# A change to a kernel

A Trainium2 kernel in raw Bass. Each change is traced through the code before it is run; then its result is given, and at the end why.

## The inputs

From the reference program:

~~~python
D_MODEL = 1024
BATCH = 1
SEQ = 2048
DEPTH = 1
DEC_BATCH = 8
DEC_SEQ = 16
PAST_LEN = 512
CHUNK = 64
D_MIX = D_MODEL
D_A = D_MIX // 2
G_A = 4
C_A = D_A // G_A
GMLP_BLOCK = 128
D_B = D_MIX - D_A
H_B = 4
DK = D_B // H_B
DV = DK
CONV_W = 4
D_QKV = 3 * D_B
DN_CHUNK = 64
D_FF = -(-8 * D_MODEL // (3 * 256)) * 256
D_IN = 2 * D_A + 4 * D_B + 2 * H_B
EPS = 1e-6
kernel_name = "hymba_gmlp_gated_deltanet_stream_step"
_drawn_inputs = setup_inputs
def setup_inputs(seed: int = 0) -> dict:
    key = jax.random.key(seed)
    ks = jax.random.split(key, 24)
    def nrm(k, shape, s):
        return jax.random.normal(k, shape, jnp.float32) * s
    dt = jnp.exp(jax.random.uniform(ks[7], (DEPTH, H_B), jnp.float32, math.log(1e-3), math.log(1e-1)))
    return {
        "x_prompt": nrm(ks[0], (BATCH, SEQ, D_MODEL), 1.0),
        "x_sample": nrm(ks[1], (DEC_BATCH, DEC_SEQ, D_MODEL), 1.0),
        "state_gdn": nrm(ks[2], (DEPTH, DEC_BATCH, H_B, DK, DV), 0.3),
        "state_conv": nrm(ks[3], (DEPTH, DEC_BATCH, CONV_W - 1, D_QKV), 1.0),
        "w_in": nrm(ks[4], (DEPTH, D_MODEL, D_IN), D_MODEL ** -0.5),
        "conv_w": nrm(ks[5], (DEPTH, CONV_W, D_QKV), CONV_W ** -0.5),
        "a_log": jnp.log(jax.random.uniform(ks[6], (DEPTH, H_B), jnp.float32, 1.0, 16.0)),
        "dt_bias": dt + jnp.log(-jnp.expm1(-dt)),
        "gdn_norm": 1.0 + nrm(ks[8], (DEPTH, DV), 0.05),
        "gmlp_ws": nrm(ks[9], (DEPTH, G_A, GMLP_BLOCK, GMLP_BLOCK), GMLP_BLOCK ** -0.5),
        "gmlp_bs": 1.0 + nrm(ks[10], (DEPTH, G_A, GMLP_BLOCK), 0.05),
        "gmlp_norm": 1.0 + nrm(ks[11], (DEPTH, D_A), 0.05),
        "w_o": nrm(ks[12], (DEPTH, D_MIX, D_MODEL), D_MIX ** -0.5),
        "norm1": 1.0 + nrm(ks[13], (DEPTH, D_MODEL), 0.05),
        "norm2": 1.0 + nrm(ks[14], (DEPTH, D_MODEL), 0.05),
        "w_gate": nrm(ks[15], (DEPTH, D_MODEL, D_FF), D_MODEL ** -0.5),
        "w_up": nrm(ks[16], (DEPTH, D_MODEL, D_FF), D_MODEL ** -0.5),
        "w_down": nrm(ks[17], (DEPTH, D_FF, D_MODEL), D_FF ** -0.5),
        "final_norm": 1.0 + nrm(ks[18], (D_MODEL,), 0.05),
    }
def setup_inputs(seed=0):
    import zlib
    import numpy as np
    out = dict(_drawn_inputs(seed))
    spreads = {}
    factors = {'gdn_norm': 3.014, 'gmlp_bs': 3.867}
    for name, (base, spread) in spreads.items():
        noise = np.random.default_rng([zlib.crc32(name.encode()), seed]).standard_normal(out[name].shape)
        drawn = base * np.exp(spread * noise) if base else spread * noise
        out[name] = __import__('jax').numpy.asarray(drawn.astype(out[name].dtype))
    for name, factor in factors.items():
        out[name] = (out[name] * factor).astype(out[name].dtype)
    return out
~~~

## The kernel

This version passes the check below. Parts that the changes do not touch are left out, as marked.

~~~python
import math
from contextlib import ExitStack
import concourse.bass as bass
from concourse import mybir
P = 128
D_MODEL = 1024
SEQ = 2048
DEC_BATCH, DEC_SEQ = 8, 16
CHUNK = 64
D_A = 512
G_A = 4
C_A = D_A // G_A
# ... lines 13 to 22 left out
        (D_A, 2 * D_A), (2 * D_A + 3 * D_B, 2 * D_A + 4 * D_B + 2 * H_B), (0, D_A)]
CUT_OF = {"q": 0, "k": 1, "v": 2, "va": 3, "z": 4, "ba": 4, "u": 5}
# ... lines 25 to 31 stand in the diff
F32R = mybir.dt.float32r
def mix_setup(nc, ctx, w_in_sb):
    def sb(name, shape, dt=F32):
        return ctx.enter_context(nc.sbuf_tensor(name, shape, dt))
    return dict(
        w_in=w_in_sb,
        ident=sb("ident", [P, P]),
        ones=sb("ones", [P, P]),
        upto=sb("upto", [P, P]),
        after=sb("after", [P, P]),
# ... lines 42 to 50 left out
def mix_phase(nc, sh, a, sample):
    TILES = 1 if sample else a["x"].shape[0]
    KC = D_MODEL // P
# ... lines 54 to 59 left out
    with nc.cleanup_on_exit(), ExitStack() as ctx:
        def sb(name, shape, dt=F32):
            return ctx.enter_context(nc.sbuf_tensor(name + tag, shape, dt))
        def sem(name):
            return nc.alloc_semaphore(name=name + tag)
        CIN = 12 * B * (CONV_W - 1 + C)
        xf = sb("xf", [P, D_MODEL])
        staging = sb("staging", [P, max(CIN + 4 * P + D_MODEL, H_B * B * P if sample else 0)])
        cin = staging[:, 0:CIN].rearrange("p (c b r) -> p c b r", c=12, b=B)
        conv = staging[:, CIN:CIN + 4 * P].rearrange("p (c i) -> p c i", c=4)
# ... lines 70 to 114 left out
        ssum = sb("ssum_m", [P, 1])
# ... lines 116 to 128 left out
        def bank(name):
            return ctx.enter_context(nc.psum_tensor(name + tag, [P, 512], F32))
# ... lines 131 to 168 left out
        def past(eng, semaphore, count):
            if not (isinstance(count, int) and count <= 0):
                eng.wait_ge(semaphore, count)
# ... lines 172 to 181 left out
        def _(sp):
# ... lines 183 to 218 left out
            def tile(m, ahead):
# ... lines 220 to 225 left out
                dst = a["y"][m] if isinstance(m, int) else a["y"][bass.ds(m, 1)].rearrange("a p n -> (a p) n")
# ... lines 227 to 514 left out
        def _(dve):
            def front(m):
                dve.wait_ge(s["rstd_ready"], m + 1)
                dve.tensor_scalar(h[:], xf[:], rstd[:, 0:1], None, ALU.mult).then_inc(s["h_ready"], 1)
# ... lines 519 to 554 left out
                    last = dve.tensor_tensor(g_upto[:, i], over_heads(sh["upto"][:]), wide(g_parts[:, i]), ALU.mult)
# ... lines 556 to 584 left out
                dve.tensor_tensor(decay[:], decay[:], over_heads(sh["upto"][:]), ALU.mult).then_inc(s["decay_ready"], 1)
# ... lines 586 to 610 left out
                dve.tensor_tensor(XT[:], XT[:], over_heads(sh["ident"][:]), ALU.add).then_inc(s["xt_ready"], 1)
# ... lines 612 to 636 left out
            def gmlp(m):
                dve.wait_ge(s["sa_pe"], m + 1)
                past(dve, s["ya_ready"], m)
                dve.tensor_tensor(ya[:], heads[3], bs[:], ALU.add).then_inc(s["ya_bias"], 1)
                dve.wait_ge(s["ya_bias"], m + 1)
                dve.wait_ge(s["u_done"], m + 1)
                dve.tensor_tensor(ya[:], ya[:], u[:], ALU.mult).then_inc(s["ya_mul"], 1)
# ... lines 644 to 807 left out
        def _(pe):
# ... lines 809 to 957 left out
            def gmlp(m):
                pe.wait_ge(s["va_done"], m + 1)
                pe.wait_ge(s["attn_ready"], m + 1)
                for c in range(G_A):
                    last = pe.matmul(heads[3][:, c], va[:, c * C_A:(c + 1) * C_A], wsT[:, c], start=True, stop=True)
                last.then_inc(s["sa_pe"], 1)
# ... lines 964 to 1042 left out
            def tile(m, par, project, fronts):
                ahead = (m + 1, 1 - par)
# ... lines 1045 to 1146 left out
MACRO = 4
EARLY = 20
RING_W = 3
def prompt_buffers(region):
    KC = D_MODEL // P
    flat = region[:].rearrange("p c n -> p (c n)")
    taken, views = 0, {}
    for name, shape, axes in (
# ... lines 1155 to 1166 stand in the diff
            ("LX", (LEVELS_OF[P], H_B, P), "p (a b c) -> p a b c"),
            ("kq_eb", (2, H_B, P), "p (a b c) -> p a b c"),
# ... lines 1169 to 1177 left out
def prompt_phase(nc, sh, region, a):
    TILES = a["x"].shape[0]
    KC = D_MODEL // P
    W = H_B * P
    NT = MACRO * P
    MACROS = TILES // MACRO
    LV = LEVELS_OF[P]
    NI = len(ORDER)
    SLOT = NI
    ITEMS = MACROS * NI
    DONE = TILES - MACRO
    ALL = ITEMS + 2 * DONE
    FRESH = [j * NI for j in range(MACROS + 1)] + [ITEMS + DONE]
# ... lines 1191 to 1200 left out
    def nth(n):
        if n >= ITEMS:
            return (n - ITEMS) % DONE
        return sum(1 for i in range(n) if kind(i) == kind(n))
# ... lines 1205 to 1207 left out
    with nc.cleanup_on_exit(), ExitStack() as ctx:
        def sb(name, shape, dt=F32):
            return ctx.enter_context(nc.sbuf_tensor(name + "_p", shape, dt))
        def sem(name):
            return nc.alloc_semaphore(name=name + "_p")
        bufs = prompt_buffers(region)
        hraw, wraw, cin, conv, plain, ba, xf, h = (
            bufs[x] for x in ("hraw", "wraw", "cin", "conv", "plain", "ba", "xf", "h"))
        rc, yT, lt, LXs, kq_eb, v_rows, k_dec = (bufs[x] for x in ("rc", "yT", "lt", "LX", "kq_eb", "v_rows", "k_dec"))
        hT_hi = sb("hT_hi", [P, KC, NT], F32R)
        hT_lo = sb("hT_lo", [P, KC, NT], F32R)
        w_hi = sb("w_hi", [P, RING_W, KC, P], F32R)
        w_lo = sb("w_lo", [P, RING_W, KC, P], F32R)
        rows_of = [xf, conv.rearrange("p a b -> p (a b)")]
        ssum = sb("ssum", [P, 1])
        rstd = sb("rstd", [P, 1])
        halo = sb("halo", [P, 12, CONV_W - 1])
        z = sb("z", [P, H_B, P])
# ... lines 1226 to 1258 left out
        def bank(name):
            return ctx.enter_context(nc.psum_tensor(name + "_p", [P, 512], F32))
# ... lines 1261 to 1287 left out
        half_stored = [sem(f"half_stored{i}") for i in range(2)]
        row_loaded = [sem(f"row_loaded{i}") for i in range(2)]
        row_stored = [sem(f"row_stored{i}") for i in range(2)]
        h2_stored = [sem(f"h2_stored{i}") for i in range(2)]
        def past(eng, semaphore, count):
            if count > 0:
                eng.wait_ge(semaphore, count)
# ... lines 1295 to 1306 left out
            def upto(t, stop):
                while done[0] < (t + MACRO) * SLOT + stop:
                    quarter(done[0] // 4, done[0] % 4)
                    done[0] += 1
# ... lines 1311 to 1315 left out
        def _(sp):
# ... lines 1317 to 1326 left out
            def store_stream(n):
                j = n // NI
                x = STREAMS.index(ORDER[n % NI])
                dst = a["rec"][j * MACRO:(j + 1) * MACRO, :, x * P:(x + 1) * P].rearrange("t p i -> p t i")
# ... lines 1331 to 1340 left out
            def load_rows(n):
                m, ring = nth(n), nth(n) % 2
                if kind(n) == "first":
                    if m < 2:
                        sp.wait_ge(plain_stored[ring], stored_by(MACROS - 1, ("z",), "plain", ring))
                    else:
                        sp.wait_ge(half_stored[ring], 16 * (m // 2))
                    sp.dma_start(plain[:, ring], a["x"][m][:, 0:HC]).then_inc(half_loaded[ring], 16)
                else:
                    sp.wait_ge(half_stored[ring], 16 * (DONE // 2))
                    if m >= 2:
                        sp.wait_ge(row_stored[ring], 16 * (m // 2))
                        sp.wait_ge(s["h_ready"], TILES + m - 1)
                    else:
                        sp.wait_ge(conv_stored[ring], stored_by(MACROS - 1, ("k", "q", "v"), "conv", ring))
                        sp.wait_ge(conv_stored[1 - ring], stored_by(MACROS - 1, ("k", "q", "v"), "conv", 1 - ring))
                        sp.wait_ge(s["h_ready"], TILES)
                    sp.dma_start(rows_of[ring][:, 0:HC], a["x1"][m][:, 0:HC]).then_inc(row_loaded[ring], 16)
                    sp.dma_start(rows_of[ring][:, HC:], a["x"][m][:, HC:]).then_inc(row_loaded[ring], 16)
            def store_rows(n):
                m, ring = nth(n), nth(n) % 2
                if kind(n) == "first":
                    sp.wait_ge(s["first_added"], m + 1)
                    sp.dma_start(a["x1"][m][:, 0:HC], plain[:, ring]).then_inc(half_stored[ring], 16)
                else:
                    sp.wait_ge(s["second_added"], m + 1)
                    sp.dma_start(a["x1"][m][:, HC:], rows_of[ring][:, HC:]).then_inc(row_stored[ring], 16)
            def store_h2(i, n):
                m = nth(n)
                sp.wait_ge(s["h2_ready"], 2 * m + i + 1)
                sp.dma_start(a["h2t"][m][:, i * HC:(i + 1) * HC], cin[:, i, 0:HC]).then_inc(h2_stored[i], 16)
            def quarter(n, part):
                if part == 0:
                    load_weights(n + 3)
                    if n in (ITEMS - NI + 1, ITEMS + 1):
                        load_wo(0 if n < ITEMS else 1)
                    if ITEMS <= n < ALL:
                        load_rows(n)
# ... lines 1379 to 1388 stand in the diff
                    if 2 <= n <= ITEMS + 1 and kind(n - 2) == "conv":
                        store_stream(n - 2)
            upto = paced(quarter)
            def load_x(m):
                past(sp, s["h_ready"], m)
                sp.dma_start(xf[:], a["x"][m]).then_inc(s["x_loaded"], 16)
            def load_streams(t):
                j = t // MACRO
                for ring in range(2):
                    sp.wait_ge(conv_stored[ring], stored_by(j, ("k", "q", "v"), "conv", ring))
                    sp.wait_ge(plain_stored[ring], stored_by(j, ("va", "u"), "plain", ring))
# ... lines 1400 to 1402 left out
            def load_z(t):
                for ring in range(2):
                    sp.wait_ge(plain_stored[ring], stored_by(t // MACRO, ("z",), "plain", ring))
# ... lines 1406 to 1427 left out
            sp.dma_start(xf[:], a["x"][0]).then_inc(s["x_loaded"], 16)
# ... lines 1429 to 1436 left out
            for t in range(-MACRO, TILES):
                slot(t)
                if t == TILES - MACRO:
                    with nc.allow_non_contiguous_dma(reason="three rows of 1536 once"):
                        sp.wait_ge(s["halo_out"], 12 * MACROS)
                        for x, lo in (("k", D_B), ("q", 0), ("v", 2 * D_B)):
                            at = "kqv".index(x) * 4
# ... lines 1444 to 1462 stand in the diff
            sp.wait_ge(s["rows_stored"], 16 * 12)
# ... lines 1464 to 1488 left out
        def _(act):
# ... lines 1490 to 1507 left out
            def keep_item(n):
# ... lines 1509 to 1514 left out
                elif kind(n) == "ba":
                    past(act, s["ba_turned"], n // NI)
                    act.activation(ba, pr[n % 2][:], ACT.Copy).then_inc(s["ba_ready"], 1)
                else:
                    past(act, plain_stored[ring], 16 * (nth(n) // 2))
                    act.activation(plain[:, ring], pr[n % 2][:], ACT.Copy).then_inc(s["plain_ready"], 1)
            def quarter(n, part):
# ... lines 1522 to 1527 left out
                if part == 2 and 1 <= n <= ITEMS:
                    keep_item(n - 1)
                if part == 3 and ITEMS + DONE < n <= ALL:
                    act.wait_ge(s["second_added"], nth(n - 1) + 1)
                    front(TILES + nth(n - 1), rows_of[nth(n - 1) % 2])
            upto = paced(quarter)
            def front(m, rows):
                if m < TILES:
                    act.wait_ge(s["x_loaded"], 16 * (m + 1))
                past(act, s["h_turned"], 2 * m)
                act.activation(h[:], rows[:], ACT.Square, accum_out=ssum[:]).then_inc(s["squared"], 1)
                act.wait_ge(s["squared"], m + 1)
                act.activation(rstd[:], ssum[:], ACT.Ln, bias=sh["eps"][:], scale=1.0 / D_MODEL).then_inc(s["ln_x"], 1)
                act.wait_ge(s["ln_x"], m + 1)
                act.activation(rstd[:], rstd[:], ACT.Exp, scale=-0.5).then_inc(s["rstd_ready"], 1)
            def gates_raw(j):
# ... lines 1544 to 1565 left out
            def rsqrt(src, count, ln_sem, ready, t, scale, bias):
                act.wait_ge(count, t + 1)
                act.activation(r[:], src, ACT.Ln, bias=bias, scale=scale).then_inc(ln_sem, 1)
# ... lines 1569 to 1622 left out
            def output_squares(t):
# ... lines 1624 to 1626 left out
                act.activation(sq_o[:], heads[2], ACT.Square).then_inc(s["sq_o_ready"], 1)
# ... lines 1628 to 1630 left out
            def slot(t):
# ... lines 1632 to 1645 left out
                if fronted(t) is not None:
                    upto(t, 9)
                    front(fronted(t), xf)
                if t >= 0:
                    for l in range(LV):
# ... lines 1651 to 1659 stand in the diff
                    scale_delta(t)
                    upto(t, 23)
# ... lines 1662 to 1665 left out
                upto(t, SLOT)
# ... lines 1667 to 1681 left out
            for m in range(MACRO):
                front(m, xf)
                if m == 1:
                    split_weights(1)
            for part in range(4):
# ... lines 1687 to 1693 stand in the diff
                if n < ALL:
                    dve.wait_ge(s["w_hi_ready"], n + 1)
                    dve.tensor_tensor(w_lo[:, n % RING_W], wraw[:, n % 2], w_hi[:, n % RING_W].bitcast(F32), ALU.subtract)\
                       .then_inc(s["w_lo_ready"], 1)
            def split_h(j, part):
                for k in (2 * part, 2 * part + 1):
                    dve.wait_ge(s["hT_hi_ready"], j * KC + k + 1)
                    dve.tensor_tensor(hT_lo[:, k], hraw[:, k], hT_hi[:, k].bitcast(F32), ALU.subtract)\
                       .then_inc(s["hT_lo_ready"], 1)
# ... lines 1703 to 1712 left out
            def conv_tap(n, i):
# ... lines 1714 to 1717 left out
                src = cin[:, ring, i:i + NT]
                if i == 0:
                    dve.wait_ge(s["halo_in"], m + 1)
                    past(dve, conv_stored[ring], 16 * (m // 2))
                    dve.tensor_scalar(conv[:, ring], src, w, None, ALU.mult).then_inc(s["tapped"], 1)
# ... lines 1723 to 1726 left out
            def quarter(n, part):
                if part > 0 and n + 1 in FRESH:
                    split_h(FRESH.index(n + 1), part - 1)
                if part == 0 and n in FRESH[1:]:
                    split_h(FRESH.index(n), 3)
                if part == 1:
                    split_weights(n + 2)
                if part == 3:
                    if 1 <= n <= ITEMS and kind(n - 1) == "conv":
                        conv_halo(n - 1)
                        conv_tap(n - 1, 0)
                elif 2 <= n <= ITEMS + 1 and kind(n - 2) == "conv":
# ... lines 1739 to 1751 stand in the diff
                if kind(n) == "first":
                    dve.wait_ge(half_loaded[ring], 16 * (m // 2 + 1))
                    dve.tensor_tensor(plain[:, ring], pr[n % 2][:], plain[:, ring], ALU.add).then_inc(s["first_added"], 1)
                else:
                    dve.wait_ge(row_loaded[ring], 32 * (m // 2 + 1))
                    own = rows_of[ring][:, HC:]
                    dve.tensor_tensor(own, pr[n % 2][:], own, ALU.add).then_inc(s["second_added"], 1)
            def h2_columns(i, m):
                dve.wait_ge(s["h_turned"], 2 * (TILES + m) + i + 1)
                past(dve, h2_stored[i], 16 * m)
                dve.tensor_tensor(cin[:, i, 0:HC].rearrange("p (c i) -> p c i", i=P), gs_cols,
                                  sh["cols"][:, COL_N2 + 4 * i:COL_N2 + 4 * i + 4].rearrange("p (c a) -> p c a", a=1)
                                  .to_broadcast([P, 4, P]), ALU.mult).then_inc(s["h2_ready"], 1)
            upto = paced(quarter)
            def scale_rows(m, rows):
                dve.wait_ge(s["rstd_ready"], m + 1)
                dve.tensor_scalar(h[:], rows[:], rstd[:, 0:1], None, ALU.mult).then_inc(s["h_ready"], 1)
            def h_columns(i, m):
                dve.wait_ge(s["h_turned"], 2 * m + i + 1)
                past(dve, s["hT_lo_ready"], KC * (m // MACRO))
                dve.tensor_tensor(hraw[:, 4 * i:4 * i + 4, (m % MACRO) * P:(m % MACRO + 1) * P], gs_cols,
                                  sh["cols"][:, 4 * i:4 * i + 4].rearrange("p (c a) -> p c a", a=1)
                                  .to_broadcast([P, 4, P]), ALU.mult).then_inc(s["hraw_ready"], 1)
            def per_tile(x):
                return x.rearrange("p (a h) -> p a h", a=1).to_broadcast([P, MACRO, H_B])
# ... lines 1777 to 1803 left out
                    last = dve.tensor_tensor(g_upto[:, i], over_heads(sh["upto"][:]), wide, ALU.mult)
# ... lines 1805 to 1807 left out
                dve.tensor_tensor(decay[:], decay[:], over_heads(sh["upto"][:]), ALU.mult).then_inc(s["decay_ready"], 1)
# ... lines 1809 to 1832 left out
                dve.tensor_tensor(XT[:], XT[:], over_heads(sh["ident"][:]), ALU.add).then_inc(s["xt_ready"], 1)
# ... lines 1834 to 1861 left out
            def gmlp(t):
                dve.wait_ge(s["sa_pe"], t + 1)
                past(dve, s["y_ready"], t)
                dve.tensor_tensor(ya[:], heads[3], bs[:], ALU.add).then_inc(s["ya_bias"], 1)
                dve.wait_ge(s["ya_bias"], t + 1)
                dve.wait_ge(s["u_ready"], t + 1)
                dve.tensor_tensor(ya[:], ya[:], rc[:, t % 2, 16:20], ALU.mult).then_inc(s["ya_mul"], 1)
# ... lines 1869 to 1898 left out
            def slot(t):
                j = (t + MACRO) // MACRO
                if t >= 0:
# ... lines 1902 to 1904 left out
                    products(t)
# ... lines 1906 to 1913 stand in the diff
                if fronted(t) is not None:
                    upto(t, 9)
                    scale_rows(fronted(t), xf)
                if t >= 0:
                    rest(t)
                for l in range(LV):
                    upto(t, 11 + 2 * l)
# ... lines 1921 to 1928 stand in the diff
                    if l == 4 and 0 <= t + 1 < TILES:
# ... lines 1930 to 1935 left out
                upto(t, SLOT)
# ... lines 1937 to 1958 left out
            for part in range(4):
# ... lines 1960 to 1966 stand in the diff
                pe.matmul(out, w_h, x_h, start=start, stop=False)
# ... lines 1968 to 1977 stand in the diff
                    pe.wait_ge(s["w_lo_ready"], n + 1)
                    if n >= 2:
                        what = {"conv": "kept", "ba": "ba_ready", "plain": "plain_ready", "first": "first_added",
                                "second": "second_added"}[kind(n - 2)]
                        pe.wait_ge(s[what], nth(n - 2) + 1)
                w = n % RING_W
                for k in (2 * part, 2 * part + 1):
                    if n in FRESH:
                        pe.wait_ge(s["hT_lo_ready"], KC * FRESH.index(n) + k + 1)
# ... lines 1987 to 1994 left out
            def turn_h2(i, m):
                pe.wait_ge(s["h_ready"], TILES + m + 1)
                pe.wait_ge(s["va_ready"], turned["va"])
                past(pe, s["h2_ready"], turned["h2"])
                for k in range(4 * i, 4 * i + 4):
                    last = pe.transpose(gs[:, (k % 4) * P:(k % 4 + 1) * P], h[:, k * P:(k + 1) * P], sh["ident"][:])
                last.then_inc(s["h_turned"], 1)
                turned["h2"] += 1
# ... lines 2003 to 2073 left out
            def gmlp(t):
                pe.wait_ge(s["va_ready"], t + 1)
                pe.wait_ge(s["attn_ready"], t + 1)
                for c in range(G_A):
                    last = pe.matmul(heads[3][:, c], va[:, c], wsT[:, c], start=True, stop=True)
                last.then_inc(s["sa_pe"], 1)
# ... lines 2080 to 2142 left out
            def slot(t):
# ... lines 2144 to 2152 left out
                if (t + MACRO) % MACRO == 1 and j < MACROS:
                    upto(t, 6)
# ... lines 2155 to 2161 stand in the diff
                for l in range(LV):
                    upto(t, 9 + 2 * l)
                    if t >= 0:
                        level_lx(l, t)
                        if l == 0:
                            keys_state(t)
# ... lines 2168 to 2174 stand in the diff
                upto(t, 21)
                if t >= 0:
# ... lines 2177 to 2194 left out
            for c in range(G_A):
                last = pe.transpose(heads[0][:, c], ws_in[:, c], sh["ident"][:])
            last.then_inc(s["ws_turned"], 1)
# ... lines 2198 to 2215 stand in the diff
            ("gate_act", (2, GROUP * P // 2), "p (a b) -> p a b"),
            ("act", (2, GROUP * P // 2), "p (a b) -> p a b"),
            ("ident", (P,), None)):
# ... lines 2219 to 2225 left out
def quarter_loads(wraw, w_o, q):
    KC, QC = D_MODEL // P, D_MODEL // QUARTERS
# ... lines 2228 to 2237 stand in the diff
    TILES = len(x_tiles)
    KC = D_MODEL // P
    FC = w_gate.shape[1] // P
    BLOCKS = FC // PER
    QC = D_MODEL // QUARTERS
    NH = D_MODEL // 512
    groups = [(g, min(GROUP, TILES - g)) for g in range(0, TILES, GROUP)]
    mixed_in = [g >= done for g, _ in groups]
    wg_dram = w_gate.rearrange("(c p) f -> p c f", p=P)
    wu_dram = w_up.rearrange("(c p) f -> p c f", p=P)
    wd_dram = w_down.rearrange("(c p) n -> p c n", p=P)
    with nc.cleanup_on_exit(), ExitStack() as ctx:
        def sb(name, shape, dt=F32):
            return ctx.enter_context(nc.sbuf_tensor(name, shape, dt))
        def sem(name):
            return nc.alloc_semaphore(name=name)
        acc, h2, y_out, squares, mraw, h2s = (bufs[x] for x in ("acc", "h2", "y_out", "squares", "mraw", "h2s"))
        wraw, wdraw, gate_act, act, fnorm, ident = (bufs[x] for x in ("wraw", "wdraw", "gate_act", "act", "fnorm", "ident"))
# ... lines 2256 to 2263 left out
        norm2_in = sb("norm2_in", [KC, P])
        norm2 = sb("norm2", [P, KC])
        eps = sb("eps_b", [P, 1])
        ssum = sb("ssum", [P, GROUP])
# ... lines 2268 to 2274 left out
        down_ps = [ctx.enter_context(nc.psum_tensor(f"down_ps{i}", [P, NH, 512], F32)) for i in range(2)]
        wo_ps = gate_ps + up_ps
        setup_loaded = sem("setup_loaded_b")
        zeroed = sem("zeroed_b")
        ident_ready = sem("ident_ready_b")
        norm2_turned = sem("norm2_turned")
        norm2_ready = sem("norm2_ready")
        x_loaded = [sem(f"x_loaded_b{t}") for t in range(GROUP)]
        m_loaded = [sem(f"m_loaded{i}") for i in range(2)]
# ... lines 2284 to 2287 left out
        squared = sem("squared_b")
# ... lines 2289 to 2295 left out
        w_loaded = [sem(f"w_loaded{c}") for c in range(PER)]
# ... lines 2297 to 2308 left out
        added = [sem(f"added{t}") for t in range(GROUP)]
# ... lines 2310 to 2315 left out
        def blocks_of(t, gi):
            return BLOCKS * sum(1 for _, n in groups[:gi] if t < n)
        def last_in(t, n):
            return n - 1 - (n - 1 - t) % 2
# ... lines 2320 to 2325 left out
        def _(sp):
            def load_quarter(q, m):
                c = q % PER
                sp.wait_ge(w_lo_ready[c], m) if m > 0 else None
                for dst, src in quarter_loads(wraw, w_o, q):
                    sp.dma_start(dst, src).then_inc(w_loaded[c], 16)
            def load_columns(b, gi):
                m = b + gi * BLOCKS
                for c in range(PER):
                    sp.wait_ge(w_lo_ready[c], uses(m, gi))
                    cols = bass.ds((b * PER + c) * P, P)
                    sp.dma_start(wraw[:, c, 0], wg_dram[:, :, cols]).then_inc(w_loaded[c], 16)
                    sp.dma_start(wraw[:, c, 1], wu_dram[:, :, cols]).then_inc(w_loaded[c], 16)
            def load_rows(b, gi):
                m = b + gi * BLOCKS
                if not (isinstance(m, int) and m == 0):
                    sp.wait_ge(wd_lo_ready, m)
                sp.dma_start(wdraw[:], wd_dram[:, bass.ds(b * PER, PER), :]).then_inc(wd_loaded, 16)
            def load_mixed(k):
# ... lines 2345 to 2363 stand in the diff
                with sp.Fori(1, BLOCKS) as b:
                    load_columns(b, gi)
                    load_rows(b, gi)
                n_next = groups[gi + 1][1] if gi + 1 < len(groups) else 0
# ... lines 2368 to 2376 left out
                for t in range(n + 1):
                    if 2 <= t + 2 < n_next:
                        load_mixed(g + n + t + 2)
                    if t > 0:
                        sp.wait_ge(y_ready, g + t)
                        sp.dma_start(y_tiles[g + t - 1], y_out[:, (g + t - 1) % 2]).then_inc(y_stored[(g + t - 1) % 2], 16)
                        if t - 1 < n_next:
                            sp.dma_start(acc[:, t - 1, :], x_tiles[g + n + t - 1]).then_inc(x_loaded[t - 1], 16)
# ... lines 2385 to 2481 left out
        def _(dve):
# ... lines 2483 to 2527 left out
            def add_quarter(q, t, gi, g, n):
                if q == 0:
                    dve.wait_ge(x_loaded[t], 16 * (gi + 1))
# ... lines 2531 to 2534 left out
            def scale_tile(t, k):
# ... lines 2536 to 2538 left out
                dve.tensor_scalar(h2[:, t % 2], acc[:, t, :], rstd[:, t:t + 1], None, ALU.mult).then_inc(h2_ready, 1)
# ... lines 2540 to 2553 left out
                split_mixed(0, t)
# ... lines 2555 to 2567 stand in the diff
                        split_columns(q % PER, quarter_uses(gi) + 1 + q // PER)
                    for t in range(n + 3):
# ... lines 2570 to 2579 left out
                block_of(0, gi, n, True)
                with dve.Fori(1, BLOCKS - 1) as b:
# ... lines 2582 to 2587 stand in the diff
                    if t < n_next:
                        split_mixed(g + n, t)
                    if t == n and n_next:
                        split_columns(1, uses((gi + 1) * BLOCKS, gi))
                    if t > 0:
# ... lines 2593 to 2596 left out
                        dve.scalar_tensor_tensor(out=y_out[:, k % 2], in0=acc[:, t - 1, :], scalar=frstd[:, t - 1:t],
                                                 in1=fnorm[:], op0=ALU.mult, op1=ALU.mult).then_inc(y_ready, 1)
        @block.tensor
        def _(pe):
# ... lines 2601 to 2604 left out
            def past(semaphore, count):
                if not (isinstance(count, int) and count == 0):
                    pe.wait_ge(semaphore, count)
            def hidden(c, h, m, half, between=None):
                cols = slice(h * half, (h + 1) * half)
                before = (PER - 1, m) if c == 0 else (c - 1, m + 1)
# ... lines 2611 to 2657 left out
            def wo_product(q, t, g, gi, n):
# ... lines 2659 to 2663 left out
                elif gi > 0:
                    pe.wait_ge((silu_done if i < 2 else act_ready)[PER - 1][i % 2], gi * BLOCKS)
# ... lines 2666 to 2672 left out
            def turn(t, g, gi):
                pe.wait_ge(h2_ready, g + t + 1)
                if t >= 2:
                    pe.wait_ge(h2s_ready, g + t - 1)
# ... lines 2677 to 2691 stand in the diff
                            wo_product(q, t, g, gi, n)
# ... lines 2693 to 2700 stand in the diff
def stream_step(nc, t, outs, scratch, streams, rows1, h2_tiles):
    y_prompt, y_sample, gdn_prompt, conv_prompt, gdn_sample, conv_sample, v_sample = outs
# ... lines 2703 to 2710 left out
    w_o = t["w_o"][0]
    with nc.sbuf_tensor("w_in_sb", [P, D_MODEL // P, weights["w_in"].shape[1]], F32) as region:
        bufs = out_buffers(region)
        with ExitStack() as ctx:
            shared = mix_setup(nc, ctx, region)
            mix_phase(nc, shared, dict(
                x=x_sample, y=scratch[n_prompt:], new_gdn=gdn_sample[0], new_conv=conv_sample[0].rearrange("b r n -> (b r) n"),
                new_v=v_sample[0].rearrange("b t n -> (b t) n"), state_gdn=t["state_gdn"][0],
# ... lines 2719 to 2725 stand in the diff
        mixed = [h2_tiles[i] for i in range(done)] + [scratch[i] for i in range(done, n_prompt + 1)]
        out_phase(nc, bufs, x_tiles, mixed, done, w_o, t["norm2"][0], t["w_gate"][0], t["w_up"][0], t["w_down"][0],
                  t["final_norm"], y_tiles)
def kernel(**inputs):
# ... lines 2730 to 2743 left out
    rows1 = nc.dram_tensor("row_tiles", (SEQ // P - MACRO, P, D_MODEL), F32, kind="Internal").ap()
    h2_tiles = nc.dram_tensor("h2_tiles", (SEQ // P - MACRO, P, D_MODEL), F32, kind="Internal").ap()
# ... lines 2746 to 2748 left out
~~~

## The check

Each version is built for the chip and then run in the instruction-level simulator with its race detector on. The run must end, and the outputs must be finite and agree with the reference within bounds. A version can fail by a data race, a semaphore race, a deadlock, NaN or inf, wrong values, a read of memory that it has not written, or a refusal by the build. The simulator fills memory that was never written with NaN and refuses most reads of bytes that still belong to an earlier tile.

## Change 1, to the kernel above

~~~diff
--- before.py
+++ after.py
@@ -25,7 +25,6 @@
 GROUP = 6
 PER = 2
 QUARTERS = 4
-AHEAD_X = 3
 ALU = mybir.AluOpType
 ACT = mybir.ActivationFunctionType
 F32 = mybir.dt.float32
@@ -1155,12 +1154,12 @@
             ("hraw", (KC, MACRO * P), "p (a b) -> p a b"),
             ("wraw", (2, KC, P), "p (a b c) -> p a b c"),
             ("cin", (2, 4 + MACRO * P), "p (a b) -> p a b"),
-            ("conv", (2, MACRO * P), "p (a b) -> p a b"),
+            ("xf", (D_MODEL,), None),
             ("plain", (2, MACRO * P), "p (a b) -> p a b"),
             ("ba", (MACRO * P,), None),
-            ("xf", (D_MODEL,), None),
+            ("spare", (504,), None),
+            ("conv", (2, MACRO * P), "p (a b) -> p a b"),
             ("h", (D_MODEL,), None),
-            ("spare", (504,), None),
             ("rc", (2, EARLY, P), "p (a b c) -> p a b c"),
             ("yT", (KC, P), "p (a b) -> p a b"),
             ("lt", (2, H_B, P), "p (a b c) -> p a b c"),
@@ -1379,10 +1378,8 @@
                 if part == 3:
                     if ITEMS < n <= ALL:
                         store_rows(n - 1)
-                    if ITEMS + DONE + 2 <= n < ALL + 2:
-                        store_h2(0, n - 2)
-                if part == 1 and ITEMS + DONE + 3 <= n < ALL + 3:
-                    store_h2(1, n - 3)
+                if part in (1, 3) and ITEMS + DONE + 3 <= n < ALL + 3:
+                    store_h2(part // 2, n - 3)
                 if part == 3:
                     if 1 <= n <= ITEMS and kind(n - 1) == "plain":
                         store_stream(n - 1)
@@ -1444,19 +1441,21 @@
                             for c in range(4):
                                 dst = a["new_conv"][:, lo + c * P:lo + (c + 1) * P].rearrange("r p -> p r")
                                 sp.dma_start(dst, halo[:, at + c]).then_inc(s["rows_stored"], 16)
-            upto(TILES - 1, SLOT + 8)
-            sp.wait_ge(s["h_turned"], 2 * (TILES + DONE))
-            for ring in range(2):
-                sp.wait_ge(row_stored[ring], 16 * (DONE // 2))
-            for dst, src in a["ahead"]:
-                sp.dma_start(dst, src).then_inc(s["ahead_loaded"], 16)
+                if t == TILES - 2:
+                    sp.wait_ge(s["hT_lo_ready"], KC * len(FRESH))
+                    for ring in range(2):
+                        sp.wait_ge(half_stored[ring], 16 * (DONE // 2))
+                    for dst, src in a["ahead"]:
+                        sp.dma_start(dst, src).then_inc(s["ahead_loaded"], 16)
+                    for dst, src in a["ahead_h2"]:
+                        sp.dma_start(dst, src).then_inc(s["ahead_loaded"], 16)
+            upto(TILES - 1, SLOT + 12)
             sp.wait_ge(s["s_ready"], TILES)
             sp.dma_start(a["new_gdn"].rearrange("h k v -> k h v"), S[:]).then_inc(s["s_stored"], 16)
             store_y(TILES - 1)
-            for dst, src in a["ahead_h2"]:
-                for i in range(2):
-                    sp.wait_ge(h2_stored[i], 16 * DONE)
-                sp.dma_start(dst, src).then_inc(s["ahead_loaded"], 16)
+            for i in range(2):
+                sp.wait_ge(h2_stored[i], 16 * DONE)
+                sp.wait_ge(row_stored[i], 16 * (DONE // 2))
             sp.wait_ge(s["ahead_loaded"], 16 * (len(a["ahead"]) + len(a["ahead_h2"])))
             sp.wait_ge(s["y_stored"], 16 * TILES)
             sp.wait_ge(s["s_stored"], 16)
@@ -1651,9 +1650,9 @@
                         upto(t, 10 + 2 * l)
                         level(l, t)
                         upto(t, 11 + 2 * l)
-                        if l == 0:
+                        if l == 1:
                             gmlp_squares(t)
-                        if l == 2:
+                        if l == 3:
                             past(act, s["o_norm_ready"], t)
                             rsqrt(heads[4], s["ssa_pe"], s["ln_a"], s["ra_ready"], t, 1.0 / C_A, sh["eps"][:])
                     upto(t, 22)
@@ -1687,7 +1686,7 @@
                 split_h(0, part)
             for t in range(-MACRO, TILES):
                 slot(t)
-            upto(TILES - 1, SLOT + 8)
+            upto(TILES - 1, SLOT + 12)
         @block.vector
         def _(dve):
             def split_weights(n):
@@ -1739,13 +1738,10 @@
                     conv_tap(n - 2, part + 1)
                 if part == 2 and ITEMS < n <= ALL:
                     add_item(n - 1)
-                if ITEMS + DONE + 2 <= n < ALL + 2:
-                    if part == 0:
-                        scale_rows(TILES + nth(n - 2), rows_of[nth(n - 2) % 2])
-                    if part == 2:
-                        h2_columns(0, nth(n - 2))
-                if ITEMS + DONE + 3 <= n < ALL + 3 and part == 0:
-                    h2_columns(1, nth(n - 3))
+                if part == 0 and ITEMS + DONE + 2 <= n < ALL + 2:
+                    scale_rows(TILES + nth(n - 2), rows_of[nth(n - 2) % 2])
+                if part in (0, 2) and ITEMS + DONE + 3 <= n < ALL + 3:
+                    h2_columns(part // 2, nth(n - 3))
             def add_item(n):
                 m, ring = nth(n), nth(n) % 2
                 dve.wait_ge(s["item_done"], n + 1)
@@ -1906,8 +1902,6 @@
                     upto(t, 7)
                     attention(t)
                     decayed_keys(t)
-                    upto(t, 8)
-                    gmlp(t)
                 if (t + MACRO) % MACRO == 1 and j < MACROS:
                     upto(t, 8)
                     gates_raw(j)
@@ -1921,8 +1915,10 @@
                     if t >= 0:
                         level(l, t)
                         if l == 0:
+                            gmlp(t)
+                        if l == 1:
                             split_gmlp_squares(t)
-                        if l == 3:
+                        if l == 4:
                             gmlp_out(t)
                     if l in (1, 3) and fronted(t) is not None:
                         h_columns(l // 2, fronted(t))
@@ -1960,7 +1956,7 @@
                 split_h(0, part)
             for t in range(-MACRO, TILES):
                 slot(t)
-            upto(TILES - 1, SLOT + 8)
+            upto(TILES - 1, SLOT + 12)
         @block.tensor
         def _(pe):
             def three(out, w_h, w_l, x_h, x_l, start, stop):
@@ -1968,10 +1964,10 @@
                 pe.matmul(out, w_h, x_l, start=False, stop=False)
                 return pe.matmul(out, w_l, x_h, start=False, stop=stop)
             def quarter(n, part):
-                if part == 1 and ITEMS + DONE + 2 <= n < ALL + 2:
+                if part == 3 and ITEMS + DONE + 2 <= n < ALL + 2:
                     turn_h2(0, nth(n - 2))
-                if part == 3 and ITEMS + DONE + 2 <= n < ALL + 2:
-                    turn_h2(1, nth(n - 2))
+                if part == 1 and ITEMS + DONE + 3 <= n < ALL + 3:
+                    turn_h2(1, nth(n - 3))
                 if n >= ALL:
                     return
                 if part == 0:
@@ -2155,7 +2151,6 @@
                     turn_gates(j)
                 if t >= 0:
                     turn_x(t)
-                    gmlp(t)
                 upto(t, 9)
                 if (t + MACRO) % MACRO == 1 and j < MACROS:
                     sum_gates(j)
@@ -2168,7 +2163,9 @@
                     upto(t, 10 + 2 * l)
                     if t >= 0:
                         level_xlx(l, t)
-                        if l == 1:
+                        if l == 0:
+                            gmlp(t)
+                        if l == 2:
                             gmlp_norm(t)
                     if l in (1, 3) and fronted(t) is not None:
                         turn_h(l // 2, fronted(t))
@@ -2198,18 +2195,18 @@
             pe.wait_ge(s["masks_r"], 1)
             for t in range(-MACRO, TILES):
                 slot(t)
-            upto(TILES - 1, SLOT + 8)
+            upto(TILES - 1, SLOT + 12)
 def out_buffers(region):
     KC = D_MODEL // P
     flat = region[:].rearrange("p c n -> p (c n)")
     taken, views = 0, {}
     for name, shape, axes in (
-            ("acc", (GROUP, D_MODEL), "p (a b) -> p a b"),
-            ("mraw", (2, KC, P), "p (a b c) -> p a b c"),
             ("wraw", (PER, 2, KC, P), "p (a b c d) -> p a b c d"),
-            ("wdraw", (PER, D_MODEL), "p (a b) -> p a b"),
             ("h2", (2, D_MODEL), "p (a b) -> p a b"),
             ("h2s", (2, KC, P), "p (a b c) -> p a b c"),
+            ("mraw", (2, KC, P), "p (a b c) -> p a b c"),
+            ("acc", (GROUP, D_MODEL), "p (a b) -> p a b"),
+            ("wdraw", (PER, D_MODEL), "p (a b) -> p a b"),
             ("y_out", (2, D_MODEL), "p (a b) -> p a b"),
             ("squares", (D_MODEL,), None),
             ("fnorm", (D_MODEL,), None),
@@ -2228,10 +2225,9 @@
     wo_dram = w_o.rearrange("(c p) n -> p c n", p=P)
     return [(wraw[:, q % PER, i].rearrange("p k i -> p (k i)").rearrange("p (k i) -> p k i", k=KC // 2),
              wo_dram[:, i * KC // 2:(i + 1) * KC // 2, q * QC:(q + 1) * QC]) for i in range(2)]
-def loads_ahead(bufs, rows, w_gate, w_up):
+def loads_ahead(bufs, w_gate, w_up):
     sides = [w.rearrange("(c p) f -> p c f", p=P) for w in (w_gate, w_up)]
-    return ([(bufs["wraw"][:, c, i], sides[i][:, :, c * P:(c + 1) * P]) for c in range(PER) for i in range(2)] +
-            [(bufs["acc"][:, t, :], rows[t]) for t in range(AHEAD_X)])
+    return [(bufs["wraw"][:, c, i], sides[i][:, :, c * P:(c + 1) * P]) for c in range(PER) for i in range(2)]
 def h2_ahead(bufs, h2_tiles):
     return [(bufs["mraw"][:, k].rearrange("p k i -> p (k i)"), h2_tiles[k]) for k in range(2)]
 def out_phase(nc, bufs, x_tiles, mixed, done, w_o, norm2_row, w_gate, w_up, w_down, final_norm, y_tiles):
@@ -2345,19 +2341,18 @@
                 if k >= 2:
                     sp.wait_ge(m_lo_ready, k - 1)
                 sp.dma_start(mraw[:, k % 2].rearrange("p k i -> p (k i)"), mixed[k]).then_inc(m_loaded[k % 2], 16)
-            for semaphore, count in ([(m_loaded[k], 16) for k in range(2)] + [(w_loaded[c], 32) for c in range(PER)] +
-                                     [(x_loaded[t], 16) for t in range(AHEAD_X)]):
+            for semaphore, count in [(m_loaded[k], 16) for k in range(2)] + [(w_loaded[c], 32) for c in range(PER)]:
                 sp.sem_inc(semaphore, count)
-            sp.dma_start(norm2_in[:], norm2_row.rearrange("(c p) -> c p", p=P)).then_inc(setup_loaded, 16)
-            sp.dma_start(fnorm[:], final_norm.rearrange("(a n) -> a n", a=1).to_broadcast([P, D_MODEL]))\
-              .then_inc(setup_loaded, 16)
             for gi, (g, n) in enumerate(groups):
                 if gi == 0:
-                    load_rows(0, gi)
                     for t in range(2, n):
                         load_mixed(t)
-                    for t in range(AHEAD_X, n):
+                    load_rows(0, gi)
+                    for t in range(n):
                         sp.dma_start(acc[:, t, :], x_tiles[t]).then_inc(x_loaded[t], 16)
+                    sp.dma_start(norm2_in[:], norm2_row.rearrange("(c p) -> c p", p=P)).then_inc(setup_loaded, 16)
+                    sp.dma_start(fnorm[:], final_norm.rearrange("(a n) -> a n", a=1).to_broadcast([P, D_MODEL]))\
+                      .then_inc(setup_loaded, 16)
                 elif mixed_in[gi]:
                     load_columns(0, gi)
                     load_rows(0, gi)
@@ -2555,13 +2550,12 @@
             split_columns(1, 0)
             for t in range(3, groups[0][1]):
                 split_mixed(0, t)
-            dve.wait_ge(norm2_turned, 1)
-            dve.tensor_copy(norm2[:], down_ps[0][:, 0, 0:KC]).then_inc(norm2_ready, 1)
-            dve.wait_ge(norm2_ready, 1)
-            dve.wait_ge(setup_loaded, 32)
             for gi, (g, n) in enumerate(groups):
                 if mixed_in[gi]:
                     e = g - done
+                    dve.wait_ge(norm2_turned, 1)
+                    dve.tensor_copy(norm2[:], down_ps[0][:, 0, 0:KC]).then_inc(norm2_ready, 1)
+                    dve.wait_ge(norm2_ready, 1)
                     for q in range(QUARTERS - 1):
                         for t in range(n):
                             add_quarter(q, t, gi, e, n)
@@ -2582,6 +2576,7 @@
                     block_of(b, gi, n, True)
                 n_next = groups[gi + 1][1] if gi + 1 < len(groups) else 0
                 block_of(BLOCKS - 1, gi, n, n_next > 0)
+                dve.wait_ge(setup_loaded, 32)
                 for t in range(n + 1):
                     if t < n:
                         add_tile(t, BLOCKS - 1 + blocks_of(t, gi))
@@ -2677,15 +2672,18 @@
                 elif gi > 0:
                     before = last_in(t, groups[gi - 1][1])
                     pe.wait_ge(added[before], blocks_of(before, gi))
+                    pe.wait_ge(norm2_ready, 1)
                 for k in range(KC):
                     last = pe.transpose(down_ps[t % 2][:, k // 4, (k % 4) * P:(k % 4 + 1) * P],
                                         h2[:, t % 2, k * P:(k + 1) * P], ident[:])
                 last.then_inc(h2_turned, 1)
-            pe.wait_ge(ident_ready, 1)
-            pe.wait_ge(setup_loaded, 32)
-            pe.transpose(down_ps[0][:, 0, 0:KC], norm2_in[:], ident[0:KC, 0:KC]).then_inc(norm2_turned, 1)
             for gi, (g, n) in enumerate(groups):
                 if mixed_in[gi]:
+                    pe.wait_ge(ident_ready, 1)
+                    pe.wait_ge(setup_loaded, 32)
+                    before = last_in(0, groups[gi - 1][1])
+                    pe.wait_ge(added[before], blocks_of(before, gi))
+                    pe.transpose(down_ps[0][:, 0, 0:KC], norm2_in[:], ident[0:KC, 0:KC]).then_inc(norm2_turned, 1)
                     for q in range(QUARTERS):
                         pe.wait_ge(w_lo_ready[q % PER], quarter_uses(gi) + q // PER + 1)
                         for t in range(n):
@@ -2693,8 +2691,6 @@
                             if q == QUARTERS - 1 and t >= 2:
                                 turn(t - 2, g - done, gi)
                     turn(n - 2, g - done, gi)
-                if gi == 0:
-                    pe.wait_ge(norm2_ready, 1)
                 block_of(0, g, gi, n)
                 with pe.Fori(1, BLOCKS) as b:
                     block_of(b, g, gi, n)
@@ -2719,7 +2715,7 @@
                 state_conv=t["state_conv"][0], norm2=t["norm2"][0], **weights), True)
             prompt_phase(nc, shared, region, dict(
                 x=x_prompt, y=scratch[0:n_prompt], new_gdn=gdn_prompt[0, 0], new_conv=conv_prompt[0, 0], rec=streams,
-                x1=rows1, h2t=h2_tiles, w_o=w_o, ahead=loads_ahead(bufs, rows1, t["w_gate"][0], t["w_up"][0]),
+                x1=rows1, h2t=h2_tiles, w_o=w_o, ahead=loads_ahead(bufs, t["w_gate"][0], t["w_up"][0]),
                 ahead_h2=h2_ahead(bufs, h2_tiles), **weights))
         done = n_prompt - MACRO
         x_tiles = [rows1[i] for i in range(done)] + x_tiles[done:]
~~~

### Trace

1. Hunks in order.
 - `AHEAD_X` is removed.
 - `prompt_buffers`: `xf`, `conv` and `spare` change places.
 - SP `quarter`: `store_h2(0, ..)` moves one item later.
 - SP tail: `ahead` and `ahead_h2` are issued at `t == TILES - 2`. `SLOT + 8` becomes `SLOT + 12` on SP, ACT, DVE and PE.
 - ACT, DVE and PE slots: `gmlp` and its followers move later (`heads[3]`, `heads[4]`).
 - DVE and PE `quarter`: `h2_columns` and `turn_h2` are re-paced.
 - `out_buffers`: new order. `loads_ahead` loses the `acc` rows.
 - `out_phase` SP: no early credit for `x_loaded`; the norm loads move later.
 - `out_phase` DVE and PE: the `norm2` transpose moves into the `mixed_in` group.
 - `stream_step`: the call loses `rows1`.

2. Constants. TILES = 16, MACRO = 4, MACROS = 4, DONE = 12. ORDER holds k, q, v, va, u and z with four columns each plus ba, so NI = 25 = SLOT, ITEMS = 100 and ALL = 124. FRESH = [0, 25, 50, 75, 100, 112]. Slot t covers quarters (t+4)·25 onward: slot 14 is quarters 450 to 474, that is n = 112 part 2 to n = 118 part 2. Slot 15 ends at 499.

3. Tail length. Quarters up to (19·25 + 25 + 12) − 1 = 511 give n ≤ 127. The last needed is n = 126 part 3, quarter 507. The extra item n = 127 meets `n >= ALL: return` on PE and the bounded conditions on the others. This closes.

4. Re-paced h2. PE runs `turn_h2(0, m)` at n = 114+m part 3 and `turn_h2(1, m)` at n = 115+m part 1. DVE runs `scale_rows` at n = 114+m part 0, then `h2_columns(0)` and `(1)` at n = 115+m parts 0 and 2. SP stores at parts 1 and 3. The counts stay alternating: `h2_ready` 2m+i+1, `h_turned` 2(TILES+m)+i+1. PE's next use waits `past(pe, s["h2_ready"], turned["h2"])`, and the DVE work that satisfies it comes earlier in DVE order than anything waiting on that turn. No cycle is seen.

5. Moved gmlp. PE issues `gmlp(t)` after `level_xlx(0)`. DVE runs `level(0, t)` and then `gmlp(t)`, which waits `sa_pe`. ACT squares at l = 1, PE `gmlp_norm` runs at l = 2, and DVE `gmlp_out` at l = 4, so the chain goes forward. The sharing of `heads[3]` and `heads[4]` with other products lies in lines left out.

6. Prompt layout, in floats per partition. hraw 8·512 = 4096: [0, 4096). wraw 2048: [4096, 6144). cin 2·(4+512) = 1032: [6144, 7176). xf 1024: [7176, 8200). plain 1024: [8200, 9224). ba 512: [9224, 9736). spare 504: [9736, 10240). conv 1024: [10240, 11264). h: [11264, 12288).

7. Out layout. wraw 2·2·8·128 = 4096: [0, 4096). h2 2048: [4096, 6144). h2s 2048: [6144, 8192). mraw 2048: [8192, 10240). acc 6·1024: [10240, 16384). Both views start from `flat` of the same region with `taken` starting at 0. The packing lines are left out, but the odd 504 of `spare` brings conv to exactly 10240, where acc starts, which agrees with plain packing.

8. `ahead` against hraw. wraw lies on [0, 4096) = hraw exactly. Could hraw still be read? SP waits `s["hT_lo_ready"], KC * len(FRESH)` = 48. The split of FRESH index 5 is the last reader, at n = 111 and n = 112 part 0, and DVE waits `hT_hi_ready` first. The last `load_wo` is at n = 101. That wait orders the load.

9. `ahead_h2` source. Do the reads of `h2_tiles[0]` and `[1]` follow their stores? There is no direct wait on `h2_stored`. SP's `store_h2(0, ..)` for m = 2 (n = 117 part 1) waits `h2_ready` ≥ 5, whose producer passed `past(dve, h2_stored[i], 16 * m)` with 32. For i = 1 (n = 117 part 3, quarter 471) it is `h2_ready` ≥ 6 after `h2_stored[1]` ≥ 32. Provided SP's partly hidden slot runs through quarter 471, tiles 0 and 1 have landed by transitivity.

10. `ahead_h2` destination. mraw [8192, 10240) covers plain, ba and spare. For plain the wait `half_stored[ring], 16 * (DONE // 2)` = 96 covers the last first-half stores. But xf runs to 8200, so mraw[:, 0] columns 0 to 7 are xf columns 1016 to 1023. The two 4-column pads of cin push xf eight floats past 8192. Is xf dead at that point?

11. It is not. `rows_of = [xf, conv...]`, and `load_rows` for kind "second" writes `rows_of[ring][:, HC:]` with ring = m % 2. HC must reach half a row, so columns 1016 to 1023 belong to the `HC:` part, loaded from `a["x"][m][:, HC:]`. Item n = 112+m is loaded at part 0. Even m use xf: n = 118 (m = 6, quarter 472, still in slot 14), n = 120, n = 122.

12. Is there any order? After slot 14 SP waits only `hT_lo_ready` and `half_stored`, both long met by then, and issues the h2 loads. Nothing waits `row_loaded[0]` for m = 6 or `row_stored[0]`. SP's own `store_rows(118)` waits `second_added` at n = 119 part 3, after these loads. So two DMAs write the same eight floats in all partitions: x[6] columns 1016 onward, and h2_tiles[0] columns 0 to 7. The Trainium skill's DMA page says two DMAs through one engine or queue are not ordered, and that only the completion semaphore orders them.

13. Further accesses. DVE's `dve.tensor_tensor(own, pr[n % 2][:], own, ALU.add)` for m = 6 reads and writes those bytes after `row_loaded[0]` only, with no wait on `ahead_loaded`; ACT's `front` reads them too. The loads of m = 8 and m = 10 overwrite mraw again, with no wait on `ahead_loaded`. The `row_stored` waits for the full `16 * (DONE // 2)` stand only at the tail, after the h2 loads. Even in a kind schedule, mraw[:, 0, 0:8] ends up holding values of x + product instead of normalised h2, so wrong values would also follow.

14. Does conv with acc repeat this? acc is now loaded only in `out_phase`, and the tail waits `row_stored[i], 16 * (DONE // 2)`. That closes, as do h2 and h2s, which are written in `out_phase`.

15. `out_phase`. groups are (0,6), (6,6), (12,5); only gi = 2 is `mixed_in`. The `norm2` transpose waits `setup_loaded` 32 and `added[before]` for bank `down_ps[0]`, and DVE copies it before `add_quarter`. `fnorm` is guarded by `dve.wait_ge(setup_loaded, 32)`. `x_loaded` loses its credit but gains real loads for t = 0 to 5, so 16 each. These close.

16. Weighing. The eight-float overlap of xf and mraw is fixed arithmetic, and the h2 load has no ordering edge with two other writers of it: the load of x[6] and DVE's add to that row. Wrong values are its consequence, but the unordered accesses come first and the race detector is on. The forecast is a data race in SBUF between the early h2 load and the row buffer xf.

Verdict before the run: it fails with a data race (chance of passing: 5 in 100).

### Result

The version deadlocked.

~~~text
DeadlockException: Deadlock detected!
simulate(): machine quiescent with 13 timeline(s) still parked — deadlock:
  Core 0: ACT waits for PE, PE waits for ACT.
  The program has branches, so an instruction said to be still to come may never run.
  Core 0: ACT is stuck at I-4294 (Activation, kernel.py:1537): h_turned_p (Sem112) is 33 and must be >= 34. PE I-13279 (Matmult, kernel.py:1996) would add 1, but comes 30 instructions after I-13244, where PE is stuck; 22 more instructions would add to it.
  Core 0: PE is stuck at I-13244 (EventSemaphore, just before kernel.py:2099): lx_ready_p (Sem172) is 84 and must be >= 85. ACT I-4300 (Activation, kernel.py:1610) would add 1, but comes 3 in
~~~

## Trying a fix

The message: ACT waits in `front` for `h_turned_p` 34, at 33; PE waits for `lx_ready_p` 85, at 84. It is cut after that. 34 is `2 * m` for m = 17, whose `front` ACT runs at n = 114 part 3, quarter 459, before level 0 of slot 14 supplies 85. The missing add is `turn_h2(1, 0)`, which the change moved to n = 115 part 1, quarter 461, behind PE's `level_xlx(0)`. Step 4 missed this cycle. Both turns must precede that level again. The second turn needs `h2_columns(0, m)` first, so PE and DVE pacing go back together, with the matching stores; delaying `front` would disturb the row ring. Steps 10 to 13 also hold: `xf` overlaps `mraw` by eight floats. A separate 2048-float block of `plain`, `ba` and `spare` mends that.

~~~diff
--- before.py
+++ after.py
@@ -1153,10 +1153,10 @@
     for name, shape, axes in (
             ("hraw", (KC, MACRO * P), "p (a b) -> p a b"),
+            ("plain", (2, MACRO * P), "p (a b) -> p a b"),
+            ("ba", (MACRO * P,), None),
+            ("spare", (512,), None),
             ("wraw", (2, KC, P), "p (a b c) -> p a b c"),
             ("cin", (2, 4 + MACRO * P), "p (a b) -> p a b"),
             ("xf", (D_MODEL,), None),
-            ("plain", (2, MACRO * P), "p (a b) -> p a b"),
-            ("ba", (MACRO * P,), None),
-            ("spare", (504,), None),
             ("conv", (2, MACRO * P), "p (a b) -> p a b"),
             ("h", (D_MODEL,), None),
@@ -1379,6 +1379,8 @@
                     if ITEMS < n <= ALL:
                         store_rows(n - 1)
-                if part in (1, 3) and ITEMS + DONE + 3 <= n < ALL + 3:
-                    store_h2(part // 2, n - 3)
+                if part == 3 and ITEMS + DONE + 2 <= n < ALL + 2:
+                    store_h2(0, n - 2)
+                if part == 1 and ITEMS + DONE + 3 <= n < ALL + 3:
+                    store_h2(1, n - 3)
                 if part == 3:
                     if 1 <= n <= ITEMS and kind(n - 1) == "plain":
@@ -1741,6 +1743,8 @@
                 if part == 0 and ITEMS + DONE + 2 <= n < ALL + 2:
                     scale_rows(TILES + nth(n - 2), rows_of[nth(n - 2) % 2])
-                if part in (0, 2) and ITEMS + DONE + 3 <= n < ALL + 3:
-                    h2_columns(part // 2, nth(n - 3))
+                if part == 2 and ITEMS + DONE + 2 <= n < ALL + 2:
+                    h2_columns(0, nth(n - 2))
+                if part == 0 and ITEMS + DONE + 3 <= n < ALL + 3:
+                    h2_columns(1, nth(n - 3))
             def add_item(n):
                 m, ring = nth(n), nth(n) % 2
@@ -1965,8 +1969,8 @@
                 return pe.matmul(out, w_l, x_h, start=False, stop=stop)
             def quarter(n, part):
+                if part == 1 and ITEMS + DONE + 2 <= n < ALL + 2:
+                    turn_h2(0, nth(n - 2))
                 if part == 3 and ITEMS + DONE + 2 <= n < ALL + 2:
-                    turn_h2(0, nth(n - 2))
-                if part == 1 and ITEMS + DONE + 3 <= n < ALL + 3:
-                    turn_h2(1, nth(n - 3))
+                    turn_h2(1, nth(n - 2))
                 if n >= ALL:
                     return
@@ -2203,7 +2207,7 @@
     for name, shape, axes in (
             ("wraw", (PER, 2, KC, P), "p (a b c d) -> p a b c d"),
+            ("mraw", (2, KC, P), "p (a b c) -> p a b c"),
             ("h2", (2, D_MODEL), "p (a b) -> p a b"),
             ("h2s", (2, KC, P), "p (a b c) -> p a b c"),
-            ("mraw", (2, KC, P), "p (a b c) -> p a b c"),
             ("acc", (GROUP, D_MODEL), "p (a b) -> p a b"),
             ("wdraw", (PER, D_MODEL), "p (a b) -> p a b"),
~~~

The second turn of each tile returns to the quarter of the `front` that needs it, ahead of PE's level wait. `mraw` becomes [4096, 6144), exactly `plain`, `ba` and the widened `spare`, so the early loads miss `xf`. The prompt layout grows by eight floats, likely to 24584 of 24640. Moved `gmlp` calls already ran through slot 13. Left-out bank sharing, or the race detector's view of the early `h2_tiles` reads, remains a risk. Passing is more likely than not. Chance of passing: 77 in 100.

The patched version deadlocked.

~~~text
DeadlockException: Deadlock detected!
simulate(): machine quiescent with 26 timeline(s) still parked — deadlock:
  core 0 I-13644: parked on DeviceAcquire { device: Engine { engine: PE, component: WAIT_STAGE }, role: OTHER, parts: DeviceParts { mask: 65535, mode: 0 } }
  core 0 I-13644: parked on SemWait { wait: SyncWait { sync_type: semaphore, id: 208, ant_name: Some("h2_ready_p"), wait_mode: sem_ge_imm, wait_value: Some(13), wait_reg: None }, receive_overhead_ns: 29 }
  core 0 I-13645: parked on DeviceAcquire { device: Engine { engine: PE, component: WAIT_STAGE }, role: OTHER, parts: DeviceParts { mask: 65535, mode: 0 } }
  core 0 I-13646: parked on DeviceAcquire { device: Engine { engine: PE, component: WAIT_STAGE }, role: OTHER, parts: DeviceParts { mask: 65535, mode: 0 } }
[cut]
~~~

### A second try, on top of the first

The run reached PE's wait for `h2_ready_p` 13, so the first fault is gone and one it hid shows. The message is cut before the other engines. Count 13 belongs to `turn_h2(1, 6)`, n = 120 part 3, quarter 483, which PE reaches by `upto(t, 9)` of slot 15, before level 0. The thirteenth add is `h2_columns(0, 6)`, quarter 482. The change removed DVE's `upto(t, 8)` together with the early `gmlp(t)`. DVE now stops at quarter 481 after `upto(t, 7)`; with no tile left to front in slot 15, as is likely, it enters `rest(t)` before quarter 482. Likely `rest(t)` or `level(0, t)` needs PE work behind quarter 483. DVE must pass quarter 482 first. Restoring that one `upto(t, 8)` does so and leaves `gmlp` in its new place.

~~~diff
--- before.py
+++ after.py
@@ -1907,4 +1907,5 @@
                     attention(t)
                     decayed_keys(t)
+                    upto(t, 8)
                 if (t + MACRO) % MACRO == 1 and j < MACROS:
                     upto(t, 8)
~~~

DVE again runs quarter 482 before `rest(t)`, which frees PE at quarter 483, as in the passing version. Later turns at quarters 487, 491 and 495 find their columns in DVE's regular `upto(t, 11 + 2 * l)` calls. The moved `gmlp` chain still runs forward through levels 0 to 4. What remains unseen is the tail, the output phase and the race detector's judgement of the early loads, so some risk stays. Chance of passing: 76 in 100.

The patched version passed the check.

The pass confirms that both waits close and that no race was reported; the patched version was not run on a chip. The patch cures both deadlocks, and gives up the whole h2 re-pacing on SP, DVE and PE. The layout hunk was not tested alone. What holds DVE before quarter 482 was a guess at `fronted`, `rest` and `level`. "Both turns must precede that level" holds only while `front` keeps its quarter and writes its squares into `h`; "would disturb the row ring" was not tested.

## Why change 1 failed

The deciding rule comes from the code and the messages: each engine meets its waits in program order, so the instruction that raises a count may not stand behind a wait that needs work which comes after the waiting instruction on its own engine, directly or through other engines. Before the change, both turns of a tile stood in PE's quarters up to that of the next `front`, and in slot 15 `upto(t, 8)` brought DVE to quarter 482, whose columns PE's second turn needed. The second fault follows the same rule: removing a pacing call leaves the quarters that it ran to the next such call, here past `rest(t)` if no tile is fronted in slot 15. The Trainium skill's hang page lists unsatisfiable waits as a cause, so a chip would hang too (not run).

The trace in hindsight. Step 4 failed. It closed with "No cycle is seen" after following only PE, DVE and SP's stores. It never visited ACT's `front`, whose `past(act, s["h_turned"], 2 * m)` guards the rewrite of `h`. Setting `if part == 3 and ITEMS + DONE < n <= ALL` beside the new `part == 1 and ITEMS + DONE + 3 <= n`, and placing both quarters against `upto(t, 10 + 2 * l)` and `level`, would have shown it.

Step 5 followed the moved `gmlp` calls and found that the chain goes forward, but did not ask which quarters the removed `upto(t, 8)` had run on DVE. Change 1's own pacing had the same weakness: `turn_h2(0, 6)` at quarter 483 waits for `h2_ready` 12, which `h2_columns(1, 5)` raises at quarter 482.

Step 13 met `front` only as a reader of `xf`, and step 16 ranked the race first, although the early loads stand after slot 14, behind the stall.

The overlap of steps 10 to 12 is sound arithmetic if the left-out lines pack plainly: `xf` ended at 8200 while `mraw` began at 8192. No run reached those loads with that layout. On the same packing, the patched version has `mraw` on [4096, 6144) and `xf` on [9224, 10248), so the overlap is gone.

To carry over. When a paced step that raises a semaphore moves to a later quarter, or a pacing call is removed, find every engine waiting on that semaphore, including guards on reuse of a buffer, and check that no work the producer needs first sits behind that wait.
